# A change to a kernel

A Trainium2 kernel in raw Bass. Each change is traced through the code before it is run; then its result is given, and at the end why.

## The inputs

From the reference program:

~~~python
D_MODEL = 2048
BATCH = 1
SEQ = 256
DEPTH = 2
DEC_BATCH = 8
DEC_SEQ = 8
PAST_LEN = 2048
PAGE_SIZE = 128
N_META = 16
N_EVEN = (DEPTH + 1) // 2
N_ODD = DEPTH // 2
D_A = D_MODEL // 2
H_A = 8
BS_A = D_A // H_A
CONV_A = 4
C_RG = 8.0
D_B = D_MODEL // 2
H_B = 8
DK_B = D_B // H_B
DV_B = D_B // H_B
CHUNK_B = 64
LB_FLOOR = 1e-30
D_C = D_MODEL // 2
GROUP_C = 16
G_C = D_C // GROUP_C
P_C = 64
D_FF = ((8 * D_MODEL // 3 + 127) // 128) * 128
CONV_F = 3
EPS = 1e-6
EVEN_SPLITS = (D_A, D_A, D_B, D_B, D_B, D_B)
EVEN_SPLIT_IDX = tuple(int(v) for v in np.cumsum(EVEN_SPLITS)[:-1])
kernel_name = "hybrid_rglru_hgrn2_s5_convffn_step"
F32 = jnp.float32
~~~

The reference program's inputs, by name, type and shape:

~~~text
x_prompt: float32 [1, 256, 2048]
x_sample: float32 [8, 8, 2048]
state_a_conv: float32 [1, 8, 3, 1024]
state_a_h: float32 [1, 8, 1024]
state_b_S: float32 [1, 8, 8, 128, 128]
state_c_re: float32 [1, 8, 64, 64]
state_c_im: float32 [1, 8, 64, 64]
state_ffn_conv: float32 [2, 8, 2, 5504]
meta_tokens: float32 [16, 2048]
g_mix: float32 [2, 2048]
w_in_e: float32 [1, 2048, 6144]
conv_a_w: float32 [1, 4, 1024]
conv_a_b: float32 [1, 1024]
w_ra: float32 [1, 8, 128, 128]
b_ra: float32 [1, 8, 128]
w_ia: float32 [1, 8, 128, 128]
b_ia: float32 [1, 8, 128]
lam_a: float32 [1, 1024]
lb_logits: float32 [1, 1024]
gn_b: float32 [1, 1024]
w_out_e: float32 [1, 2048, 2048]
w_in_c: float32 [1, 2048, 1024]
lam_re: float32 [1, 64, 64]
lam_im: float32 [1, 64, 64]
log_dt: float32 [1, 64]
bmat_re: float32 [1, 64, 64, 16]
bmat_im: float32 [1, 64, 64, 16]
cmat_re: float32 [1, 64, 16, 64]
cmat_im: float32 [1, 64, 16, 64]
d_skip: float32 [1, 1024]
w_glu_v: float32 [1, 1024, 2048]
w_glu_g: float32 [1, 1024, 2048]
g_ffn: float32 [2, 2048]
w_up: float32 [2, 2048, 5504]
w_gate: float32 [2, 2048, 5504]
conv_f_w: float32 [2, 3, 5504]
conv_f_b: float32 [2, 5504]
w_down: float32 [2, 5504, 2048]
g_final: float32 [2048]
~~~

## The kernel

This version passes the check below. Parts that the changes do not touch are left out, as marked.

~~~python
import numpy as np
import concourse.bass as bass
from concourse import mybir
from contextlib import ExitStack
F32 = mybir.dt.float32
F32R = mybir.dt.float32r
U32 = mybir.dt.uint32
ALU = mybir.AluOpType
ACT = mybir.ActivationFunctionType
ds = bass.ds
P = 128
D = 2048
DC = D // P
META, SEQ = 16, 256
TP = META + SEQ
NS, LS = 8, 8
T = TP + NS * LS
# ... lines 18 to 29 left out
CH = 16
STEP = 4
BLK = 1 + CH + NS
XW = STEP * BLK
QUARTER = PAIRS // 4
DEAD = META - 2
PCH = TP // CH
LEVELS = (0, 1, 2, 4, 8, 16, 32, 64, 128, 256)
SUB = 32
NLV = len(LEVELS)
LVR, LVT = 16, NLV
# ... lines 41 to 44 left out
AVW = 2 * P + CH
CREDIT = 4
BANK_CREDIT = 3
# ... lines 48 to 63 left out
        self.eng, self.sem, self.base, self.k, self.i, self.per = eng, sem, 0, 0, None, 0
# ... lines 65 to 80 left out
    def enter(self, i, per, first=0):
        self.base += self.k - first * per
        self.k, self.i, self.per = 0, i, per
# ... lines 84 to 87 left out
class Phase:
    def __init__(self, name, bodies, tiles, groups, banks, tile0, group0):
        self.name, self.bodies, self.tiles, self.groups, self.banks = name, bodies, tiles, groups, banks
# ... lines 91 to 95 left out
    def group(self, i, r):
        return i * self.groups + (self.group0 + r)
# ... lines 98 to 125 left out
def build(nc, a, o):
    PH, _ = plan()
    ctx = ExitStack()
    with ctx:
        def sb(name, shape, dt=F32):
            return ctx.enter_context(nc.sbuf_tensor(name, shape, dt))
        def sem(name):
            return ctx.enter_context(nc.semaphore(name))
        X = sb("X", [P, DC, T])
# ... lines 135 to 138 left out
        ident = sb("ident", [P, P])
# ... lines 140 to 150 left out
        def place(name, shape, at, dt=F32):
            t = nc.alloc_sbuf_tensor_at(name, shape, dt, offset=arena + at)
            size = 4 * int(np.prod(shape[1:]))
            assert arena + at + size <= nc.sbuf_usable_end, (name, arena + at + size - nc.sbuf_usable_end)
            return t, at + size + (-size % 32)
        act, at_h = place("act", [P, 16, 2, T], 0, F32R)
        h, at_u = place("h", [P, DC, 2, T], at_h, F32R)
        def union(at, *items):
            out = []
            for name, shape in items:
                t, at = place(name, shape, at)
# ... lines 162 to 174 stand in the diff
        ENDS = (AV[:, 0, 2 * P:2 * P + CH], AV[:, 1, P:P + CH])
        QS_PAST = (QS[:, 0:160].rearrange("p (q x) -> p q x", x=40)[:, :, 0:LS], QS[:, 152:248].rearrange("p (q x) -> p q x", x=24)[:, :, 0:LS])
        sqj, tsq, tss, DG = union(0, ("sqj", [P, 3, 4, D // 4]), ("tsq", [P, 3, 4]), ("tss", [P, 4]), ("DG", [P, 3, P]))
        XC, RT = union(14 * slot_bytes, ("XC", [P, T]), ("RT", [P, T]))
        UPW = 2 + TP + NS * (2 + LS)
        UP, CV, GT, AC, SF, NCF, srow, orow = union(
            at_u, ("UP", [P, UPW]), ("CV", [P, UPW]), ("GT", [P, T]), ("AC", [P, T]),
            ("SF", [P, NS * 2, FFC]), ("NCF", [P, 1 + NS, 2, FFC]), ("srow", [P, 6, P]), ("orow", [P, 7, P]))
        BT, BX, st5 = union(0, ("BT", [P, 8, STEP, 2, P]), ("BX", [P, 2, 8, P]), ("st5", [P, NS, 2, PAIRS]))
        cq, = union(14 * slot_bytes, ("cq", [P, PAIRS, C5]))
        cp, = union(at_u + 11424, ("cp", [P, PAIRS, C5]))
        m0, m1 = union(0, ("m0", [P, 2, 2 * QUARTER * BLK]), ("m1", [P, 2, 2 * QUARTER * BLK]))
# ... lines 187 to 202 left out
        skip5, = union(at_u + 4 * (8 * STEP * XW + STEP * 8 * 2 * C5), ("skip5", [P, 8, C5]))
        tw5, = union(at_u + 11424, ("tw5", [P, 2, PAIRS]))
        r5, CN, io5, Bn = union(at_f, ("r5", [PAIRS, 16, P]), ("CN", [P, 2, 8, P5]), ("io5", [2 * PAIRS, NS, P]),
                                ("Bn", [P, 2, PAIRS, C5]))
        CX, = union(at_f, ("CX", [P, 2, 8, P]))
        CTs5 = (CT1, CT2, CT3, CT4)
        GS, VT = union(at_u, ("GS", [P, T]), ("VT", [P, T]))
        yo, = union(at_h, ("yo", [P, 3, D]))
        yg, sql, rs3 = union(at_u, ("yg", [P, 2, T]), ("sql", [P, T]), ("rs3", [P, 3]))
        wide = [ctx.enter_context(nc.psum_tensor(f"banks{4 * i}", [P, 4, 512], F32)) for i in range(2)]
        bank = [wide[i // 4][:, i % 4, :] for i in range(8)]
# ... lines 214 to 219 stand in the diff
        landed = [sem(f"landed{s}") for s in range(RING)]
        rounded = sem("rounded")
        split = sem("split")
        used = sem("used")
        evac = sem("evac")
# ... lines 225 to 239 left out
        lv_ready, lv_done, lv_taken = sem("lv_ready"), sem("lv_done"), sem("lv_taken")
        ks_end, tvm, masks_made, qs_zero = sem("ks_end"), sem("tvm"), sem("masks_made"), sem("qs_zero")
        conv_in, ct, xc, gates, gates_read = sem("conv_in"), sem("ct"), sem("xc"), sem("gates"), sem("gates_read")
        aa, th, t_in, mu, b_ready, ga, oa = sem("aa"), sem("th"), sem("t_in"), sem("mu"), sem("b_ready"), sem("ga"), sem("oa")
# ... lines 244 to 249 stand in the diff
        up_in, cv0, cv2, gelu, prod = sem("up_in"), sem("cv0"), sem("cv2"), sem("gelu"), sem("prod")
        sf_in, sf_t, sf_c = sem("sf_in"), sem("sf_t"), sem("sf_c")
        nc_t, nc_c, nc_v = sem("nc_t"), sem("nc_c"), sem("nc_v")
        in5, a5v, a5a, t5, x5, x5a, x5v, st_in = (sem(n) for n in ("in5", "a5v", "a5a", "t5", "x5", "x5a", "x5v", "st_in"))
# ... lines 254 to 261 left out
        sql_made, sums, mean_inv, root, by_dve, by_act = (
            sem(n) for n in ("sql_made", "sums", "mean_inv", "root", "by_dve", "by_act"))
# ... lines 264 to 276 left out
        def x_columns(eng, g):
            xp, xsm = a["x_prompt"][0], a["x_sample"].rearrange("s t d -> (s t) d")
            cols = slice(g * (D // 4), (g + 1) * (D // 4))
            for t, r0, r1, src in ((0, 0, META, a["meta_tokens"]), (0, META, P, xp[0:P - META]), (1, 0, P, xp[P - META:2 * P - META]),
                                   (2, 0, META, xp[2 * P - META:SEQ]), (2, META, META + NS * LS, xsm)):
                eng.dma_start(xin[r0:r1, t, cols], src[:, cols]).then_inc(x_in[g], 16)
# ... lines 283 to 290 left out
        def padded(t, start, pitch):
            return t[:, start:start + NS * pitch].rearrange("p (s w) -> p s w", w=pitch)
        def samples(t):
            return t[:, TP:T].rearrange("p (s w) -> p s w", w=LS)
        def decays(h):
            if h == 1:
# ... lines 297 to 302 stand in the diff
            n = -(-level_cols(h) // SUB)
            return [*range(n // 4 * 4, n), *range(n // 4 * 4)]
        def halves_of(t, h, half):
            return t.rearrange("p (b two w) -> p b two w", two=2, w=h)[:, :, half, :]
        EM_AT = {1: 0, 2: 168, 4: 252, 8: 294, 16: 311, 32: 319, 64: 323}
        XAs, CTs = padded(XA, 3 + TP, 3 + LS), padded(CT, 3 + TP, 3 + LS)
        UPs, CVs = padded(UP, 2 + TP, 2 + LS), padded(CV, 2 + TP, 2 + LS)
        OUT_T = (META, META + P, T - P)
        PIECES = [(t, slice(64 if t == 2 else 0, P), slice(c, c + D // 2)) for t in (0, 1, 2) for c in (0, D // 2)]
# ... lines 312 to 328 left out
        def into_blocks(eng, first, second, plane):
            for g in range(2):
                rowsl = slice(g * P5, (g + 1) * P5)
# ... lines 332 to 344 left out
        def _(e):
            e.dma_start(ident[:], a["c_ident"]).then_inc(consts_in, 16)
# ... lines 347 to 390 left out
            for n, (done, k) in enumerate(((by_dve, 0), (by_act, 2), (by_dve, 1), (by_act, 3), (by_dve, 4), (by_act, 5))):
                t, rowsl, cols = PIECES[k]
                e.wait_ge(done, n // 2 + 1)
                e.dma_start(ys[:, cols] if t == 2 else yp[t * P:(t + 1) * P, cols], yo[rowsl, t, cols]).then_inc(out_dma, 16)
        @block.scalar
        def _(e):
            sc = nc.scalar
            def round_tile(ph, i, j):
                e.wait_ge(landed[j % RING], (ph.slot_use(i, j) + 1) * 16)
                e.wait_ge(used, ph.tile(i, j) + 1 + RING)
                sc.activation(wh[:, j % RING, :], raw[:, j % RING, :], ACT.Copy).then_inc(rounded, 1)
            def hi_of_x(ph, i, r, g, c):
                e.wait_ge(evac, ph.group(i, r) + 1 + BANK_CREDIT)
                sc.activation(part(h, c, 0), one(X, c), ACT.Copy, scale=prm[:, ds(c + g, 1)]).then_inc(h_hi, 1)
# ... lines 405 to 412 left out
            def row_columns(q):
# ... lines 414 to 416 left out
                sc.activation(prm[:, c0:c0 + w], RB[q % 4][:, 0:w], ACT.Copy).then_inc(rows_c, 1)
            def round_first(j):
                e.wait_ge(landed[j], 16)
                sc.activation(wh[:, j, :], raw[:, j, :], ACT.Copy).then_inc(rounded, 1)
            row_columns(0)
            e.wait_ge(rows_c, 1)
            for g in range(4):
                for c in range(4 * g, 4 * g + 4):
                    e.wait_ge(x_t, c + 1)
                    sc.activation(h[:, c, 0, :], XB[c % 6][:, 0:T], ACT.Copy, scale=col("g_mix", c)).then_inc(h_hi, 1)
# ... lines 427 to 444 left out
            def head(i, ended):
                n = i + 1
                for j in range(12):
# ... lines 448 to 452 left out
                    if j == 1:
                        e.wait_ge(evac, ph.group(i, 0) + 1 + BANK_CREDIT)
                        sc.activation(FM[:], FZ[:], ACT.Sigmoid).then_inc(sg, 1)
                        sc.activation(K[:, 0:T], FZ[:], ACT.Sigmoid, scale=-1.0).then_inc(sk, 1)
                    if j == 7:
# ... lines 458 to 463 stand in the diff
                        e.wait_ge(lv_ready, i * LVR + 6)
                        for r in range(2):
                            c0 = TP + r * 4 * LS
# ... lines 467 to 475 stand in the diff
                        e.wait_ge(gates, n)
                        sc.activation(RT[:], BM[0][:, 0:T], ACT.Sigmoid, bias=dcol("b_ra", i))
                        sc.activation(IG[:], BM[1][:, 0:T], ACT.Sigmoid, bias=dcol("b_ia", i)).then_inc(gates_read, 1)
                        e.wait_ge(gates_read, n)
                        sc.activation(AA[:], RT[:], ACT.Exp, scale=tiny[:, 0, ds(i, 1)]).then_inc(aa, 1)
                        sc.activation(CT[:, 0:T], RT[:], ACT.Tanh, scale=tiny[:, 0, ds(i, 1)]).then_inc(th, 1)
                    if j == 11:
                        e.wait_ge(t_in, n)
                        sc.activation(RT[:], RT[:], ACT.Sqrt, scale=-1.0).then_inc(mu, 1)
                        e.wait_ge(past_read, n)
# ... lines 486 to 493 stand in the diff
            def states_stored(i):
                e.wait_ge(s_done, i * NS + 2 * NS)
                e.wait_ge(sr_copied, i + 1)
                e.dma_start(o["p_b_S"][0, 0, ds(i, 1)].rearrange("a k v -> k (a v)"), SR[:]).then_inc(s_out, 16)
                e.dma_start(o["s_b_S"][0, :, ds(i, 1)].rearrange("s a k v -> k s (a v)"), SS[:]).then_inc(s_out, 16)
            def output_taken(i):
                e.wait_ge(inter, i + 2)
                sc.activation(OB[:], BO[:, 0:T], ACT.Copy)
                sc.activation(W[:], BO[:, 0:T], ACT.Square).then_inc(oo, 1)
            def end_of(i, j):
                n = i + 1
                if j == 0:
# ... lines 506 to 512 stand in the diff
                    e.wait_ge(oa, n)
                    sc.activation(part(act, i * 2, 0), HH[:], ACT.Copy).then_inc(act_hi, 1)
                if j == 5:
                    e.wait_ge(oinv, n)
                    sc.activation(SB[:], SB[:], ACT.Sqrt).then_inc(osq, 1)
                if j == 6:
                    e.wait_ge(ob, n)
                    sc.activation(part(act, i * 2 + 1, 0), OB[:], ACT.Copy).then_inc(act_hi, 1)
# ... lines 521 to 545 left out
            def store_rows(src, parts, dst_p, dst_s):
                for q, r0, n, whose, to in parts:
                    dst = dst_p if whose == "p" else dst_s
                    e.dma_start(dst[to:to + n], src[r0:r0 + n, q, :]).then_inc(out_dma, 16)
            def past_copied(l, qs):
                for q in qs:
                    w = min(P, 688 - q * P)
                    e.wait_ge(sf_t, l * 6 + q + 1)
                    sc.activation(SF.rearrange("p a f -> p (a f)")[:, q * P:q * P + w], TB[q % 4][:, 0:w], ACT.Copy).then_inc(sf_c, 1)
            def last_copied(l, qs):
                for q in qs:
                    w = min(P, 774 - q * P)
                    e.wait_ge(nc_t, 3 + l * 7 + q + 1)
                    sc.activation(orow[0:w, q, :], TB[q % 4][0:w, 0:P], ACT.Copy).then_inc(nc_c, 1)
            with e.Fori(2, 4) as i:
                wout(i)
            for q in range(3):
                w = (P, 216 - P, 72)[q]
                e.wait_ge(nc_t, q + 1)
                sc.activation(orow[0:w, q, :], TB[q][0:w, 0:P], ACT.Copy).then_inc(nc_c, 1)
# ... lines 566 to 576 left out
            def to_tokens(ph, i, j):
                r = j % 2
                if j >= 2:
                    e.wait_ge(evac, ph.group(i, r) + 1 + BANK_CREDIT)
                    e.wait_ge(y_t, i * 2 + (r + 1))
                    sc.activation(yg[:, r, :], one(X, i * 2 + r), ACT.Copy, scale=prm[:, ds(i * 2 + (COL["g_final"] + r), 1)]).then_inc(yg_done, 1)
# ... lines 583 to 586 left out
            def ffn(l, gnext):
                for p, (f0, n) in enumerate(PARTS):
                    ph = PH[f"up{l}{p}"]
                    cc = l * FFC + f0
                    def up(i, first=False):
                        for j in range(4):
# ... lines 593 to 603 left out
                            if j == 3:
                                e.wait_ge(prod, i + (cc + 1))
                                sc.activation(part(act, i, 0), AC[:], ACT.Copy).then_inc(act_hi, 1)
# ... lines 607 to 642 left out
            def poles(b, j):
# ... lines 644 to 653 left out
                if (b, j) == (4, 0):
                    e.wait_ge(t5, 2)
                    for r in range(2):
                        for hb in range(2):
                            for g in range(2):
                                rowsl = slice(g * P5, (g + 1) * P5)
# ... lines 660 to 662 left out
                    sc.activation(st5.rearrange("p s r k -> p (s r k)"), bank[2], ACT.Copy).then_inc(c0_made, 1)
# ... lines 664 to 668 left out
            for i in range(4):
                for j in range(4):
# ... lines 671 to 680 left out
                    if (i, j) in BX_COPIED:
                        k = BX_COPIED.index((i, j))
                        for b in range(4):
                            r, hb = b // 2, b % 2
                            e.wait_ge(bt_t, 4 * k + b + 1)
                            sc.activation(BT[:, 4 * hb:4 * hb + 4, k, r, :], bank[3 + b].rearrange("p (j n) -> p j n", j=4),
                                          ACT.Copy).then_inc(bt_c, 1)
            for j in range(8):
                e.wait_ge(x5, j + 1)
                take_x(lambda to, x: sc.activation(to, x, ACT.Copy), j).then_inc(x5a, 1)
            e.wait_ge(ct4_zero, 1)
            for g in range(2):
                rowsl = slice(g * P5, (g + 1) * P5)
# ... lines 694 to 700 left out
            sc.activation(SCt[:, :, :, 0:PCH:4], SC[:, 0:PCH:4].rearrange("p c r q -> p r q c"), ACT.Copy).then_inc(fourth, 1)
            sc.activation(fin5[:, 0], SC[:, PCH - 1], ACT.Copy).then_inc(fin_made, 1)
# ... lines 703 to 705 left out
            def ends(u):
                q = slice(u * QUARTER, (u + 1) * QUARTER)
                sc.activation(sp5[:, u % SPREAD_RING, :, :, 3, :], SCt[:, :, q, 0:CH], ACT.Copy).then_inc(ends5, 1)
            for u in range(SPREAD_RING):
                ends(u)
            for k in range(8):
# ... lines 712 to 720 left out
                sc.activation(act[:, k, 0, :], ys, ACT.Copy).then_inc(act_hi, 1)
# ... lines 722 to 734 left out
            for b, (s0, n) in enumerate(((0, 4), (4, 4), (8, 1))):
                e.wait_ge(fs_t, b + 1)
                sc.activation(io5o[:, s0:s0 + n, :].rearrange("p s n -> p (s n)"), TB[b][0:2 * PAIRS, 0:n * P], ACT.Copy).then_inc(fs_c, 1)
# ... lines 738 to 760 left out
            for k in (2, 3, 5):
                t, rowsl, cols = PIECES[k]
                sc.activation(yo[rowsl, t, cols], yo[rowsl, t, cols], ACT.Copy, scale=rs3[rowsl, t:t + 1]).then_inc(by_act, 1)
# ... lines 764 to 766 left out
        def _(e):
# ... lines 768 to 774 left out
            with e.Fori(0, HEADS) as i:
                n = i + 1
                e.dma_start(WR[:, 0, :], a["w_ra"][0, ds(i, 1)].rearrange("a k n -> k (a n)")).then_inc(wr_in, 16)
                e.dma_start(WR[:, 1, :], a["w_ia"][0, ds(i, 1)].rearrange("a k n -> k (a n)")).then_inc(wr_in, 16)
# ... lines 779 to 783 left out
                e.wait_ge(evac, PH["head"].group(i, 1) + 1 + BANK_CREDIT)
                e.wait_ge(inter, i + 1)
                gp.tensor_tensor(QF[:], Q[:], FM[:], ALU.mult).then_inc(lv_ready, 1)
                for s in range(1, NLV - 1):
# ... lines 788 to 790 left out
                    if h < 128:
                        q, k = halves_of(QF[:, 0:cols], h, 1), halves_of(K[:, 0:cols], h, 0)
                        gp.tensor_tensor(q, q, by(0), ALU.mult).then_inc(lv_ready, 1)
                        gp.tensor_tensor(k, k, by(1), ALU.mult).then_inc(lv_ready, 1)
                    else:
                        gp.tensor_tensor(K[:, 0:P], K[:, 0:P], decays(h)[:, 1:2].to_broadcast([P, P]), ALU.mult).then_inc(lv_ready, 1)
                    if s == 6:
                        e.wait_ge(s_done, i * NS + NS)
                        e.wait_ge(s_out, i * 32 + 16)
                        f = decays(8)[:, 2 * PCH:2 * PCH + NS]
                        ends = st.mark(gp.tensor_tensor(FE[:], f, ones[:, 0:NS], ALU.mult))
                        e.dma_start(SS[:], a["state_b_S"][0, :, ds(i, 1)].rearrange("s a k v -> k s (a v)")).then_inc(ss_in, 16)
                e.wait_ge(lv_done, i * NLV + NLV)
                e.wait_ge(lv_ready, i * LVR + LVR)
# ... lines 805 to 812 stand in the diff
                gp.tensor_tensor(IG[:, 1:T], IG[:, 1:T], RT[:, 1:T], ALU.mult).then_inc(b_ready, 1)
                st.leave(HEADS)
            def squares(ph, groups, norm):
                e.wait_ge(ms_done, norm)
                st.then(gp.memset(ssq[:], 0.0))
                bodies = ph.bodies - (norm == 4)
                with e.Fori(0, bodies) as i:
                    st.enter(i, 2)
                    for r in range(2):
                        e.wait_ge(evac, ph.group(i, groups[r]) + 1 + BANK_CREDIT)
# ... lines 823 to 825 left out
                if norm == 4:
                    e.wait_ge(evac, ph.group(bodies, groups[0]) + 1 + BANK_CREDIT)
# ... lines 828 to 856 left out
            at = lambda n: (AP5[:, 1, n], AP5[:, 2, n])
# ... lines 858 to 871 left out
            e.wait_ge(evac, PH["win"].group(0, 0) + BANK_CREDIT)
            e.wait_ge(out_dma, 16 * (STORES_A + STORES_F))
            gp.memset(U5[:], 0.0).then_inc(u5_zero, 1)
            gp.tensor_tensor(skip5[:], eye5[:].unsqueeze(1).to_broadcast([P, 8, C5]),
                             prm[:, COL["d_skip"]:COL["d_skip"] + 8].unsqueeze(2).to_broadcast([P, 8, C5]), ALU.mult).then_inc(skip_made, 1)
            st.then(gp.memset(BX[:], 0.0))
            for g in range(2):
                rowsl = slice(g * P5, (g + 1) * P5)
# ... lines 880 to 883 left out
            for k in range(1, STEP):
# ... lines 885 to 890 left out
                for g in range(2):
                    rowsl = slice(g * P5, (g + 1) * P5)
# ... lines 893 to 903 left out
            for j0 in (0, 4):
# ... lines 905 to 908 left out
                if j0 == 0:
                    e.wait_ge(evac, PH["glu"].group(0, 0) + BANK_CREDIT)
# ... lines 911 to 918 left out
        def _(e):
# ... lines 920 to 939 left out
            v.memset(tiny[:, 11, 2:3], 0.0).then_inc(evac, BANK_CREDIT)
            v.memset(tiny[:, 11, 3:4], 0.0).then_inc(inter, 1)
            v.memset(tiny[:, 11, 4:5], 0.0).then_inc(s_done, NS)
# ... lines 943 to 947 left out
            v.memset(AL[:], 0.0)
            v.memset(QS[:], 0.0).then_inc(qs_zero, 1)
            e.wait_ge(consts_in, 16)
            for w in EM_AT:
                n = P // (2 * w)
                at = EM_AT[w]
                st.then(v.tensor_reduce(EM[:, at:at + n], halves_of(ident[:], w, 0), mybir.AxisListType.X, ALU.add))
                v.tensor_copy(EM[:, at + n:at + 2 * n], EM[:, at:at + n])
                if w <= 8:
                    n3 = 40 // w if w < 8 else 1
                    v.tensor_copy(EM[:, at + 2 * n:at + 2 * n + n3], EM[:, at:at + n3])
# ... lines 959 to 967 stand in the diff
                v.tensor_tensor(wl[:, j, :], raw[:, j, :], wh[:, j, :].bitcast(F32), ALU.subtract).then_inc(split, 1)
            for c in range(DC):
                e.wait_ge(h_hi, c + 1)
                v.tensor_copy(X[:, c, :], XB[c % 6][:, 0:T])
# ... lines 972 to 976 left out
            v.tensor_reduce(tss[:, 0:2], tsq[:, 0:2, :], mybir.AxisListType.X, ALU.add)
            st.then(v.tensor_reduce(tss[0:80, 2:3], tsq[0:80, 2:3, :], mybir.AxisListType.X, ALU.add))
# ... lines 979 to 982 left out
            v.memset(K[:, T:3 * P], 0.0).then_inc(once, 1)
# ... lines 984 to 1014 left out
            def take(i, dst, r):
                multiplied(ph, i, 2 * r + 1)
                v.tensor_tensor(dst, bank[ph.bank(r)][:, 0:T], rs[:], ALU.mult).then_inc(evac, 1)
                e.wait_ge(evac, ph.group(i, r) + 1 + BANK_CREDIT)
            def head(i, ended):
                n = i + 1
                def level(s):
# ... lines 1022 to 1031 left out
                    elif h < P:
                        nb = P // (2 * h)
                        pairs = AT01.rearrange("p c (b two w) -> p c b two w", two=2, w=h)[:, :, :, 1, :]
                        own = EM[:, EM_AT[h]:EM_AT[h] + 2 * nb].bitcast(U32).rearrange("p (c b) -> p c b", c=2).unsqueeze(3)
                        ins = v.copy_predicated(pairs, own.to_broadcast([P, 2, nb, h]), src[:, 0:P].rearrange("p (c b w) -> p c b w", c=2, w=h))
                        if h <= 8:
                            cols = level_cols(h) - 2 * P
                            nb = cols // (2 * h)
                            at = EM_AT[h] + P // h
# ... lines 1041 to 1049 left out
                for j in range(12):
                    if ended and j == 0:
                        end_of(i - 1, -1)
                    if j == 2:
                        e.wait_ge(sk, n)
                        st.then(v.tensor_scalar(FM[:], FM[:], tiny[:, 2, ds(i, 1)], tiny[:, 1, ds(i, 1)], ALU.mult, ALU.add))
                        v.tensor_scalar(K[:, 0:T], K[:, 0:T], tiny[:, 2, ds(i, 1)], None, ALU.mult).then_inc(gated, 1)
# ... lines 1057 to 1071 left out
                    if j == 7:
# ... lines 1073 to 1075 left out
                        v.tensor_tensor(XAs[:, :, 3:3 + LS], samples(pv), samples(rs), ALU.mult).then_inc(evac, 1)
# ... lines 1077 to 1088 left out
                        v.scalar_tensor_tensor(out=samples(XC), in0=XAs[:, :, 0:LS], scalar=dcol("conv_a_w", i),
                                               in1=CTs[:, :, 0:LS], op0=ALU.mult, op1=ALU.add).then_inc(xc, 1)
                    if j == 9:
                        take(i, GB[:], 4)
                    if j == 9:
                        e.wait_ge(sbg, n)
                        st.then(v.scalar_tensor_tensor(out=GB[:], in0=GB[:], scalar=dcol("gn_b", i), in1=SB[:],
                                                       op0=ALU.mult, op1=ALU.mult))
                    if j == 10:
                        e.wait_ge(th, n)
                        st.then(v.tensor_tensor(RT[:], AA[:], AA[:], ALU.mult))
# ... lines 1100 to 1109 stand in the diff
            def end_of(i, j):
                n = i + 1
                if j == -1:
                    take(i, GA[:], 5)
                if j == 1:
                    e.wait_ge(b_ready, n)
                    h0 = prm[:, COL["a_h"]:COL["a_h"] + 64].rearrange("p (s c) -> p s c", c=HEADS)[:, :, ds(i, 1)].rearrange("p s c -> p (s c)")
                    st.then(v.tensor_tensor(HH[:, 0:NS], AA[:, TP:T:LS], h0, ALU.mult))
                    st.then(v.tensor_tensor(IG[:, TP:T:LS], IG[:, TP:T:LS], HH[:, 0:NS], ALU.add))
                    st.then(v.memset(AA[:, TP:T:LS], 0.0))
# ... lines 1120 to 1123 left out
                    v.tensor_tensor(HH[:], HH[:], GA[:], ALU.mult).then_inc(oa, 1)
                if j == 2:
                    chain(i)
                if j == 3:
                    e.wait_ge(act_hi, i * 2 + 1)
                    v.tensor_tensor(part(act, i * 2, 1), HH[:], part(act, i * 2, 0).bitcast(F32), ALU.subtract).then_inc(act_lo, 1)
                if j == 5:
                    e.wait_ge(oms, n)
                    st.then(v.tensor_scalar(SB[:], BO[:, 0:T], 1.0 / P, EPS, ALU.mult, ALU.add))
                    v.reciprocal(SB[:], SB[:]).then_inc(oinv, 1)
                if j == 6:
                    e.wait_ge(osq, n)
                    st.then(v.tensor_tensor(OB[:], OB[:], SB[:], ALU.mult))
                    v.tensor_tensor(OB[:], OB[:], GB[:], ALU.mult).then_inc(ob, 1)
                    e.wait_ge(act_hi, i * 2 + 2)
                    v.tensor_tensor(part(act, i * 2 + 1, 1), OB[:], part(act, i * 2 + 1, 0).bitcast(F32), ALU.subtract).then_inc(act_lo, 1)
# ... lines 1140 to 1144 left out
            def add_to_x(ph, i, r, j, b=None):
                c = i * 2 + r
                multiplied(ph, i, j)
                v.tensor_tensor(one(X, c), one(X, c), bank[ph.bank(r) if b is None else b][:, 0:T], ALU.add).then_inc(evac, 1)
# ... lines 1149 to 1234 left out
            def ffn(l, gnext, norm_next):
                for p, (f0, n) in enumerate(PARTS):
# ... lines 1237 to 1240 left out
                    def up(i, first=False):
                        for j in range(4):
# ... lines 1243 to 1250 left out
                            if j == 1:
# ... lines 1252 to 1254 left out
                                v.tensor_tensor(UPs[:, :, 2:2 + LS], samples(pv), samples(rs), ALU.mult).then_inc(evac, 1)
# ... lines 1256 to 1265 left out
                            if j == 3:
                                multiplied(ph, i, 3)
                                v.tensor_tensor(GT[:], bank[1][:, 0:T], rs[:], ALU.mult).then_inc(evac, 1)
                                e.wait_ge(evac, ph.group(i, 1) + 1 + BANK_CREDIT)
                                e.wait_ge(gelu, i + (cc + 1))
                                v.tensor_tensor(AC[:, 0:TP], GT[:, 0:TP], CV[:, 0:TP], ALU.mult)
                                v.tensor_tensor(samples(AC), samples(GT), CVs[:, :, 0:LS], ALU.mult).then_inc(prod, 1)
# ... lines 1273 to 1307 left out
            for i in range(ph.bodies):
                for j in range(4):
# ... lines 1310 to 1319 left out
                    if j % 2:
# ... lines 1321 to 1324 left out
                        ins.then_inc(evac, 1)
# ... lines 1326 to 1331 left out
            def scan_pairs(u0, u1):
# ... lines 1333 to 1335 left out
                for i in range(1, 4):
# ... lines 1337 to 1344 left out
                    else:
                        v.tensor_tensor(SC[:, :, :, q].rearrange("p c r q -> p r q c"), cur[:, :, :, 0:PCH], m(m0)[:, :, :, 0:PCH], ALU.add)
                        v.tensor_tensor(cur[:, :, :, PCH:n], cur[:, :, :, PCH:n], m(m0)[:, :, :, PCH:n], ALU.add).then_inc(scan5, u1 - u0)
# ... lines 1348 to 1352 left out
            group = SC[:, 1:PCH].rearrange("p (g m) r q -> p r g m q", m=4)
# ... lines 1354 to 1406 left out
            with e.Fori(0, ph.bodies) as i:
                st.enter(i, 2)
                for j in range(4):
                    if j % 2:
# ... lines 1411 to 1413 left out
                        v.tensor_tensor(one(X, c), one(X, c), VT[:], ALU.add).then_inc(evac, 2)
# ... lines 1415 to 1419 left out
            e.wait_ge(evac, PH["down12"].group(7, 1) + 1 + BANK_CREDIT)
            v.tensor_tensor(sql[:], X[:, DC - 1, :], X[:, DC - 1, :], ALU.mult).then_inc(sql_made, 1)
# ... lines 1422 to 1426 left out
            for k in (0, 1, 4):
                t, rowsl, cols = PIECES[k]
                v.tensor_scalar(yo[rowsl, t, cols], yo[rowsl, t, cols], rs3[rowsl, t:t + 1], None, ALU.mult).then_inc(by_dve, 1)
        @block.tensor
        def _(e):
# ... lines 1432 to 1446 left out
            def free(ph, i, r):
                e.wait_ge(evac, ph.group(i, r) + (1 + BANK_CREDIT - ph.banks))
# ... lines 1449 to 1452 left out
            def mean_squares(n):
                e.wait_ge(ssq_added, n * DC)
                pe.matmul(BO[:, 0:T], ones[:], ssq[:], start=True, stop=True).then_inc(ms_done, 1)
# ... lines 1456 to 1461 left out
            def rows_turned(q):
                w = (80, 86, 86, 86, 86, 88, 64, 96, 96)[q]
                pe.transpose(RB[q % 4][:, 0:w], rows[0:w, q, :], ident[0:w, 0:w]).then_inc(rows_t, 1)
# ... lines 1465 to 1467 left out
            for c in range(DC):
# ... lines 1469 to 1472 left out
                for t in range(3):
                    n = (P, P, T - 2 * P)[t]
                    ins = pe.transpose(XB[c % 6][:, t * P:t * P + n], xin[0:n, t, c * P:(c + 1) * P], ident[0:n, 0:n])
                ins.then_inc(x_t, 1)
            ph = ph_head = PH["head"]
            def level(i, s):
                h, out = LEVELS[s], BA[s % 2]
                if s == 0:
                    e.wait_ge(evac, ph_head.group(i, 1) + 1 + BANK_CREDIT)
# ... lines 1482 to 1487 stand in the diff
                if h < SUB:
                    for b in key_blocks(h):
                        t0, p0 = b * SUB, b * SUB % P
                        w = min(SUB, level_cols(h) - t0)
                        if h == 0:
                            ins = pe.matmul(out[p0:p0 + SUB, t0:t0 + w], K[:, t0:t0 + SUB], Q[:, t0:t0 + w], start=True, stop=True)
                        else:
                            ins = pe.matmul(out[p0:p0 + SUB, t0 // 2:(t0 + w) // 2].rearrange("p (b w) -> p b w", w=h), K[:, t0:t0 + SUB],
                                            halves_of(QF[:, t0:t0 + w], h, 1), start=True, stop=True)
# ... lines 1497 to 1506 left out
            def head(i, ended):
                n = i + 1
                for j in range(12):
# ... lines 1510 to 1530 left out
                    if j == 10:
                        past_states(i)
                    if ended:
                        end_of(i - 1, j)
                    if j == 7:
# ... lines 1536 to 1545 stand in the diff
                        pe.matmul(BM[0][:, 0:T], WR[:, 0, :], XC[:], start=True, stop=True)
                        pe.matmul(BM[1][:, 0:T], WR[:, 1, :], XC[:], start=True, stop=True).then_inc(gates, 1)
            def past_states(i):
                e.wait_ge(tv_copied, i + 1)
                e.wait_ge(ss_in, (i + 1) * 16)
                e.wait_ge(past_q, i + 1)
                for r in range(2):
                    for q in range(4):
                        ins = pe.matmul(BO[32 * q:32 * q + 32, 0:P], QS[:, r * P + 32 * q:r * P + 32 * q + 32], SS[:, 4 * r + q, :],
                                        start=r == 0, stop=r == 1)
                ins.then_inc(past_read, 1)
# ... lines 1557 to 1566 stand in the diff
                    e.wait_ge(lv_taken, n * LVT)
                    e.wait_ge(tv_copied, n)
# ... lines 1569 to 1575 stand in the diff
                    e.wait_ge(tk_copied, n)
                    e.wait_ge(tvm, n)
                    e.wait_ge(oo, n)
                    if isinstance(i, int):
# ... lines 1580 to 1589 stand in the diff
                    e.wait_ge(oo, n)
                    if not isinstance(i, int):
                        e.wait_ge(s_done, n * NS + NS)
                    pe.matmul(BO[:, 0:T], ones[:], W[:], start=True, stop=True).then_inc(oms, 1)
            head(0, False)
# ... lines 1595 to 1613 left out
            e.wait_ge(evac, ph.group(0, 0) + BANK_CREDIT - 2)
            early(ph, 0, keys_turned)
            e.wait_ge(evac, ph.group(0, 0) + BANK_CREDIT - 1)
# ... lines 1617 to 1620 left out
            e.wait_ge(evac, ph.group(0, 0) + BANK_CREDIT)
# ... lines 1622 to 1635 left out
            def past_turned(l, qs):
                for q in qs:
# ... lines 1638 to 1640 left out
                    pe.transpose(TB[q % 4][:, 0:w], srow[0:w, q, :], ident[0:w, 0:w]).then_inc(sf_t, 1)
            def last_turned(l, qs):
                flat = NCF.rearrange("p s r f -> p (s r f)")
                for q in qs:
# ... lines 1645 to 1647 left out
                    pe.transpose(TB[q % 4][0:w, 0:P], flat[:, q * P:q * P + w], ident[:]).then_inc(nc_t, 1)
# ... lines 1649 to 1651 left out
            for q, src in enumerate((flatn[:, 0:P], flatn[:, P:216], hlast.rearrange("p s c -> p (s c)"))):
                pe.transpose(TB[q][0:src.shape[1], 0:P], src, ident[:]).then_inc(nc_t, 1)
# ... lines 1654 to 1698 left out
            def ffn(l):
                split_h = DC * (2 if l == 0 else 4)
                for p, (f0, n) in enumerate(PARTS):
                    ph = PH[f"up{l}{p}"]
                    def up(i, first=False):
                        for j in range(4):
                            if l == 1 and first and j == 0:
                                e.wait_ge(evac, ph.group(0, 0) + BANK_CREDIT - 2)
# ... lines 1707 to 1766 left out
            e.wait_ge(evac, PH["glu"].group(0, 0) + BANK_CREDIT - 2)
            e.wait_ge(bt_c, 4 * STEP)
            for j in range(8):
                if j == 1:
                    e.wait_ge(k_spread, 1)
                    e.wait_ge(evac, PH["glu"].group(0, 0) + BANK_CREDIT)
# ... lines 1773 to 1869 left out
~~~

## The check

Each version is built for the chip and then run in the instruction-level simulator with its race detector on. The run must end, and the outputs must be finite and agree with the reference within bounds. A version can fail by a data race, a semaphore race, a deadlock, NaN or inf, wrong values, a read of memory that it has not written, or a refusal by the build. The simulator fills memory that was never written with NaN and refuses most reads of bytes that still belong to an earlier tile.

## Change 1, to the kernel above

~~~diff
--- before.py
+++ after.py
@@ -162,13 +162,13 @@
                 out.append(t)
             return out
         xin, rows = union(at_u, ("xin", [P, 3, D]), ("rows", [P, 9, P]))
-        (XA, CT, IG, AA, HH, GA, Q, FZ, V, GB, SB, K, FM, QF, W, OB, TK, TV, TVM, WR, SS, SR, FE, FT, AV, AL, EM, M4, SEL, OT, QS) = union(
+        (XA, CT, IG, AA, HH, GA, Q, FZ, V, GB, SB, K, FM, QF, W, OB, TK, TV, TVM, WR, SS, SR, FE, FT, AV, AL, EM, M2, SEL, OT, QS, K2, V2) = union(
             at_u, ("XA", [P, 363]), ("CT", [P, 363]), ("IG", [P, T]), ("AA", [P, T]), ("HH", [P, T]), ("GA", [P, T]),
             ("Q", [P, T]), ("FZ", [P, T]), ("V", [P, T]), ("GB", [P, T]), ("SB", [P, T]), ("K", [P, 3 * P]),
-            ("FM", [P, T]), ("QF", [P, T]), ("W", [P, T]), ("OB", [P, T]), ("TK", [P, 3, P]), ("TV", [P, 3, P]),
-            ("TVM", [P, NS // 2, P]), ("WR", [P, 2, P]), ("SS", [P, NS, P]), ("SR", [P, P]), ("FE", [P, NS]),
-            ("FT", [P, 368]), ("AV", [P, 2, AVW]), ("AL", [P, T - 2 * P]), ("EM", [P, 339]), ("M4", [P, NS // 2]), ("SEL", [P, 8 * LS]), ("OT", [P, P]),
-            ("QS", [P, 2 * P]))
+            ("FM", [P, T]), ("QF", [P, T]), ("W", [P, T]), ("OB", [P, T]), ("TK", [P, 3, P]), ("TV", [P, 4, P]),
+            ("TVM", [P, 2, P]), ("WR", [P, 2, P]), ("SS", [P, NS, P]), ("SR", [P, P]), ("FE", [P, NS]),
+            ("FT", [P, 368]), ("AV", [P, 2, AVW]), ("AL", [P, T - 2 * P]), ("EM", [P, 339]), ("M2", [P, 2]), ("SEL", [P, 8 * LS]), ("OT", [P, P]),
+            ("QS", [P, 2 * P]), ("K2", [P, P]), ("V2", [P, P]))
         slot_bytes = 2 * T * 4
         AT01 = AV[:, :, 0:P]
         AX = AV[:, 0, P:2 * P]
@@ -214,6 +214,7 @@
         BA = (bank[3], bank[4])
         BM = (bank[5], bank[6])
         BO = bank[7]
+        UPDATE = (BM[0][:, 0:2 * P], BM[1][:, 0:2 * P], BO[:, 0:2 * P], BA[0][:, P:3 * P])
         XB = (*bank[1:5], bank[6], bank[0])
         RB = (bank[5], bank[3], bank[4], bank[6])
         TB = bank[4:8]
@@ -244,6 +245,7 @@
         kt, tk_copied = sem("kt"), sem("tk_copied")
         vt, tv_copied, sr_copied = sem("vt"), sem("tv_copied"), sem("sr_copied")
         past_read, past_copied_out, past_q = sem("past_read"), sem("past_copied_out"), sem("past_q")
+        v_paired, k_paired = sem("v_paired"), sem("k_paired")
         u_ready, s_done, inter = sem("u_ready"), sem("s_done"), sem("inter")
         sbg, oo, oms, oinv, osq, ob = sem("sbg"), sem("oo"), sem("oms"), sem("oinv"), sem("osq"), sem("ob")
         wr_in, ss_in, s_out = sem("wr_in"), sem("ss_in"), sem("s_out")
@@ -297,6 +299,9 @@
                 return FM[:, 0:T]
             at, n = DECAYS[h]
             return FT[:, at:at + n]
+        def by_pairs(t):
+            x = t[:, 2 * P:2 * P + 4 * LS]
+            return bass.AP(x.tensor, x.offset, [list(x.ap[0]), [2 * LS, 4], [1, 4 * LS]])
         def level_cols(h):
             return T if h <= 4 else TP if h == 8 else TP - CH
         def key_blocks(h):
@@ -458,6 +463,9 @@
                         e.wait_ge(conv_in, n)
                         sc.activation(CT[:, 0:360], XA[:, 3:363], ACT.Identity, scale=dcol("conv_a_w", i, 24),
                                       bias=dcol("conv_a_b", i)).then_inc(ct, 1)
+                    if j == 6:
+                        e.wait_ge(evac, ph.group(i, 2) + 1 + BANK_CREDIT)
+                        sc.activation(V2[:].rearrange("p (g x) -> p g x", g=4), by_pairs(V), ACT.Copy).then_inc(v_paired, 1)
                     if j == 8:
                         if not ended:
                             e.wait_ge(qs_zero, 1)
@@ -467,9 +475,11 @@
                             ins = sc.activation(QS_PAST[r], QF[:, c0:c0 + 4 * LS].rearrange("p (q w) -> p q w", q=4), ACT.Copy)
                         ins.then_inc(past_q, 1)
                         e.wait_ge(vt, n)
-                        sc.activation(TV[:, 0:2, :], BO[:, 0:256].rearrange("p (a n) -> p a n", a=2), ACT.Copy)
-                        sc.activation(TV[0:80, 2, :], BO[0:80, 256:384], ACT.Copy).then_inc(tv_copied, 1)
+                        sc.activation(TV[:, 0:3, :], BO[:, 0:384].rearrange("p (a n) -> p a n", a=3), ACT.Copy)
+                        sc.activation(TV[0:80, 3, :], BO[0:80, 384:512], ACT.Copy).then_inc(tv_copied, 1)
                     if j == 9:
+                        e.wait_ge(lv_ready, i * LVR + 9)
+                        sc.activation(K2[:].rearrange("p (g x) -> p g x", g=4), by_pairs(K), ACT.Copy).then_inc(k_paired, 1)
                         e.wait_ge(evac, ph.group(i, 4) + 1 + BANK_CREDIT)
                         sc.activation(SB[:], GB[:], ACT.Sigmoid).then_inc(sbg, 1)
                     if j == 10:
@@ -486,8 +496,7 @@
                         sc.activation(OT[:], BO[:, 0:P], ACT.Copy).then_inc(past_copied_out, 1)
             def keys_taken(i):
                 e.wait_ge(kt, i + 1)
-                sc.activation(TK[:, 0:2, :], BM[0][:, 0:256].rearrange("p (a n) -> p a n", a=2), ACT.Copy)
-                sc.activation(TK[0:80, 2, :], BM[0][0:80, 256:384], ACT.Copy).then_inc(tk_copied, 1)
+                sc.activation(TK[:], BM[0][:, 0:384].rearrange("p (a n) -> p a n", a=3), ACT.Copy).then_inc(tk_copied, 1)
             def gate_made(i):
                 e.wait_ge(evac, ph_head.group(i, 5) + 1 + BANK_CREDIT)
                 sc.activation(GA[:], GA[:], ACT.Gelu_apprx_tanh).then_inc(ga, 1)
@@ -506,7 +515,7 @@
                     keys_taken(i)
                     gate_made(i)
                 if j == 1:
-                    e.wait_ge(u_ready, i * 3 + 3)
+                    e.wait_ge(u_ready, i + 1)
                     e.wait_ge(s_out, i * 32 + 16)
                     sc.activation(SR[:], BA[0][:, 0:P], ACT.Copy).then_inc(sr_copied, 1)
                 if j == 2:
@@ -805,8 +814,8 @@
                 gp.tensor_tensor(K[:, 0:TP - CH], K[:, 0:TP - CH], decays(CH)[:, PCH - 1:PCH].to_broadcast([P, TP - CH]), ALU.mult)                     .then_inc(ks_end, 1)
                 st.need(ends)
                 e.wait_ge(tv_copied, n)
-                gp.tensor_tensor(TVM[0:80], TV[0:80, 2:3, :].to_broadcast([80, NS // 2, P]),
-                                 M4[0:80].unsqueeze(2).to_broadcast([80, NS // 2, P]), ALU.mult).then_inc(tvm, 1)
+                gp.tensor_tensor(TVM[:], TV[:, 2:3, :].to_broadcast([P, 2, P]), M2[:].unsqueeze(2).to_broadcast([P, 2, P]), ALU.mult) \
+                    .then_inc(tvm, 1)
                 e.wait_ge(gates_read, n)
                 st.then(gp.tensor_tensor(IG[:], IG[:], XC[:], ALU.mult))
                 e.wait_ge(mu, n)
@@ -959,9 +968,9 @@
             for j in range(4):
                 v.tensor_copy(SEL[:, j * LS:(j + 1) * LS], ident[:, 40 * j:40 * j + LS])
                 v.tensor_copy(SEL[:, (4 + j) * LS:(5 + j) * LS], ident[:, 24 * (j + 1):24 * (j + 1) + LS])
-            for r0, u0 in ((0, 0), (32, 2), (64, 4)):
-                own = ident[r0:r0 + 32, CH + u0 * LS:CH + (u0 + 4) * LS].rearrange("p (m w) -> p m w", w=LS)
-                ins = v.tensor_reduce(M4[r0:r0 + 32], own, mybir.AxisListType.X, ALU.add)
+            own = ident[:].rearrange("p (g m w) -> p m g w", g=4, w=LS)
+            for m in range(2):
+                ins = v.tensor_reduce(M2[:, m:m + 1], own[:, 2 + m], mybir.AxisListType.XY, ALU.add)
             ins.then_inc(masks_made, 1)
             def split_first(j):
                 e.wait_ge(rounded, j + 1)
@@ -1100,10 +1109,10 @@
                         v.scalar_tensor_tensor(out=RT[:], in0=RT[:], scalar=1.0, in1=CT[:, 0:T], op0=ALU.add, op1=ALU.mult) \
                             .then_inc(t_in, 1)
             def chain(i):
-                e.wait_ge(u_ready, 3 * i + 3)
+                e.wait_ge(u_ready, i + 1)
                 e.wait_ge(inter, i + 2)
                 for u in range(NS):
-                    kv, at = (BM[0], u) if u < 2 else (BM[1], u - 2) if u < 6 else (BO, u - 6)
+                    kv, at = UPDATE[u // 2], u % 2
                     v.scalar_tensor_tensor(out=SS[:, u, :], in0=SS[:, u, :], scalar=FE[:, u:u + 1],
                                            in1=kv[:, at * P:(at + 1) * P], op0=ALU.mult, op1=ALU.add) \
                         .then_inc(s_done, 1)
@@ -1482,6 +1491,8 @@
                     e.wait_ge(gated, i + 1)
                 else:
                     e.wait_ge(lv_ready, i * LVR + min(2 * s - 1, LVR))
+                if s == 0:
+                    e.wait_ge(s_done, i * NS + NS)
                 if s >= 2:
                     e.wait_ge(lv_taken, i * LVT + (s - 1))
                 key = lambda k: K[:, k * P:(k + 1) * P]
@@ -1536,10 +1547,11 @@
                         if ended:
                             e.wait_ge(oinv, i)
                         e.wait_ge(evac, ph.group(i, 2) + 1 + BANK_CREDIT)
-                        for k in range(3):
-                            w = min(P, T - k * P)
-                            ins = pe.transpose(BO[0:w, k * P:(k + 1) * P], V[:, k * P:k * P + w], ident[:])
-                        ins.then_inc(vt, 1)
+                        for k in range(2):
+                            pe.transpose(BO[:, k * P:(k + 1) * P], V[:, k * P:(k + 1) * P], ident[:])
+                        pe.transpose(BO[0:T - 2 * P, 3 * P:4 * P], V[:, 2 * P:T], ident[:])
+                        e.wait_ge(v_paired, n)
+                        pe.transpose(BO[:, 2 * P:3 * P], V2[:], ident[:]).then_inc(vt, 1)
                     if j == 9:
                         e.wait_ge(xc, n)
                         e.wait_ge(wr_in, n * 32)
@@ -1557,10 +1569,10 @@
             def keys_turned(i):
                 e.wait_ge(ks_end, i + 1)
                 e.wait_ge(gates_read, i + 1)
-                for k in range(3):
-                    w = min(P, T - k * P)
-                    ins = pe.transpose(BM[0][0:w, k * P:(k + 1) * P], K[:, k * P:k * P + w], ident[:])
-                ins.then_inc(kt, 1)
+                for k in range(2):
+                    pe.transpose(BM[0][:, k * P:(k + 1) * P], K[:, k * P:(k + 1) * P], ident[:])
+                e.wait_ge(k_paired, i + 1)
+                pe.transpose(BM[0][:, 2 * P:3 * P], K2[:], ident[:]).then_inc(kt, 1)
             def end_of(i, j):
                 n = i + 1
                 if j == 0:
@@ -1569,7 +1581,7 @@
                     e.wait_ge(past_copied_out, n)
                     pe.matmul(BO[:, 0:TP], TV[:, 0, :], AV[:, 0, :], start=True, stop=False)
                     pe.matmul(BO[:, P:TP], TV[:, 1, :], AV[:, 1, 0:P + CH], start=False, stop=True)
-                    pe.matmul(BO[:, 2 * P:T], TV[0:80, 2, :], AL[0:80], start=False, stop=True, skip_group_check=True)
+                    pe.matmul(BO[:, 2 * P:T], TV[0:80, 3, :], AL[0:80], start=False, stop=True, skip_group_check=True)
                     ins = pe.matmul(BO[:, TP:T], OT[:], SEL[:], start=False, stop=True, skip_group_check=True)
                     ins.then_inc(inter, 1)
                 if j == 1:
@@ -1580,10 +1592,10 @@
                         e.wait_ge(oinv, n)
                     for k, rn in enumerate((P, P, CH)):
                         pe.matmul(BA[0][:, 0:P], TK[0:rn, k, :], TV[0:rn, k, :], start=k == 0, stop=k == 2)
-                    for out, r0, rn, m0, mn in ((BM[0], 0, 32, 0, 2), (BM[1], 32, 32, 0, 4), (BO, 64, 16, 2, 2)):
-                        ins = pe.matmul(out[:, 0:mn * P], TK[r0:r0 + rn, 2, :],
-                                        TVM[r0:r0 + rn, m0:m0 + mn, :].rearrange("p m v -> p (m v)"), start=True, stop=True)
-                        ins.then_inc(u_ready, 1)
+                    for g in range(4):
+                        rowsl = slice(32 * g, 32 * g + 32)
+                        ins = pe.matmul(UPDATE[g], TK[rowsl, 2, :], TVM[rowsl].rearrange("p m v -> p (m v)"), start=True, stop=True)
+                    ins.then_inc(u_ready, 1)
                 if j == 3:
                     e.wait_ge(sr_copied, n)
                 if j == 5:
~~~

### Trace

1. Hunks in order.
- Allocation: TV becomes [P,4,P], TVM [P,2,P], M4 becomes M2 [P,2], and K2 and V2 [P,P] are appended.
- UPDATE names BM[0][:, 0:256], BM[1][:, 0:256], BO[:, 0:256], BA[0][:, 128:384], which are banks 5, 6, 7, 3.
- Semaphores v_paired and k_paired are new.
- by_pairs is an overlapping view with steps 16 and 1 and counts 4 and 32.
- Scalar: V2 copy at j 6, wider TV copy, K2 copy at j 9, one TK copy, u_ready wait i+1.
- Pool: TVM is built on 128 partitions.
- Vector: M2 masks; chain waits u_ready i+1 and reads UPDATE.
- Tensor: level 0 waits s_done; V and K transposes use V2 and K2; the prompt tail uses TV plane 3; four 32-row updates share one u_ready.

2. Is by_pairs in range and right? TP = 272 and T = 336. Group g covers columns 256+16g to 287+16g: 256..287, 272..303, 288..319, 304..335. The last column is 335, inside V (336) and K (384). The second 16 columns of group g are 272+16g..287+16g, which are samples 2g and 2g+1. Group 0 starts with prompt columns 256..271, so rows 0:16 of TK and TV plane 2 still serve the CH = 16 term of SR.

3. Do the masks fit? ident as (g m w) with g=4, w=8 gives m=4. own[:, 2] sums columns 32g+16..32g+23, and own[:, 3] sums 32g+24..32g+31. So M2[:, 0] is 1 on sample 2g's rows and M2[:, 1] on sample 2g+1's. XY over [P,4,8] gives [P,1]. UPDATE[u//2] with at = u%2 matches: u=0 bank 5 first half, u=5 bank 7 second half, u=7 bank 3 columns 256:384.

4. Is K final when K2 copies it? The copy waits `lv_ready, i * LVR + 9`. The count is 1 for QF, then two per step with h < 128: h=1 gives 3, h=2 gives 5, h=4 gives 7, h=8 gives 9, h=64 gives 15, h=128 gives 16 = LVR. level_cols is T for h up to 4, 272 at 8, and 256 afterwards. Samples are finished at 7 and columns 256:272 at 9, taking the omitted `cols` to be level_cols(h). The ks_end product touches 0:256 only. K2 therefore reads finished columns.

5. Who orders reuse of K2 and V2? PE reads V2 before vt, and the scalar queue waits `vt, n` at j 8 before the next V2 write. PE reads K2 before kt, and keys_taken waits `kt, i + 1` before the next j 9. The vector rewrite of V follows a later PE product, and PE passed `v_paired, n` before that, so the scalar read of V is covered. The next writer of the K columns that K2 copies is scalar itself, after its wait on `kt, i + 1`, and PE passed `k_paired, i + 1` before kt.

6. Can the new waits hang? At j 6 scalar needs group 2, tiles 4 and 5. The same queue at j 9 already needs group 4, tiles 8 and 9, so the spacing is gentler. The j 9 wait needs PE level 4. The level schedule is left out; j 8 already needs lv_ready 6, so level 3 is reached by then. No cycle shows in the printed lines.

7. Are transposed bytes all written? BO gets 0:128, 128:256, 384:512 on 80 rows, and 256:384 on 128 rows. Scalar reads three full planes, then rows 0:80 of 384:512. BM[0] has three full planes before the TK copy. TV[0:80, 3] meets AL[0:80]. Nothing unwritten is read. BO ends at column 512, which fills one 2 KiB bank exactly.

8. Are the four updates legal? Row slices start at 0, 32, 64 and 96, allowed tile positions, each output is 256 fp32 in one bank, and the four banks differ. Update 3 shares bank 3 with SR. Its start=True clears has_written bits, but the SR group has ended at k=2, so its data stays.

9. Is bank 3 protected from the next head? Level 0 writes BA[0]. It waits `s_done, i * NS + NS`; the initial credit is 8, so for i=0 it passes at once, and for i=1 it needs 16, all of chain(0). SR's copy is covered by `sr_copied, n` at j 3. For BO, the oms product waits `s_done, n * NS + NS` inside the loop; in the peeled end the waits around oinv put the update after it. The bank use straight after the last head is left out.

10. Do u_ready counts agree? One increment per head, and both printed waits are i+1. PE matmuls complete in order, so the increment on update 3 covers SR and all four. Omitted lines cannot be checked.

11. Who reads bank 3 after u_ready? Scalar: `e.wait_ge(u_ready, i + 1)`, `e.wait_ge(s_out, i * 32 + 16)`, then `sc.activation(SR[:], BA[0][:, 0:P], ACT.Copy).then_inc(sr_copied, 1)`. Vector: `e.wait_ge(u_ready, i + 1)`, `e.wait_ge(inter, i + 2)`, then u=6 and u=7 read BA[0][:, 128:256] and BA[0][:, 256:384]. Both take all four quadrants of bank 3. Is there an edge? In chain, nothing waits sr_copied. Scalar waits no s_done before the copy. The s_out wait belongs to earlier stores. inter precedes u_ready on PE and orders nothing here. Before the change chain read banks 5, 6 and 7 only, so SR had bank 3 to scalar alone.

12. Does a read against a read count? The Trainium skill's page on PSUM says any two of TensorE, ScalarE and VectorE on one bank × quadrant at once collide, reads against reads included and disjoint columns included, and colliding readers mostly get wrong data. So this pair is a bank conflict if no semaphore orders it. Whether the detector reports read against read is not stated; that is the main doubt.

13. Space: sizes padded to 32 bytes change by +512 (TV), -1024 (TVM), 0 (M2), +1024 (K2, V2), net +512. The total cannot be formed. WR now sits at at_u+26560..27584, still over `rows` (24576..29184) as before. EM, M2, SEL, AL and QS stay above 31 KiB, clear of xin and rows.

14. Weighing: arithmetic, masks, counts and reuse of the new buffers close. What stays open is bank 3, read by scalar for SR and by vector for samples 6 and 7. The forecast is a bank conflict reported as a race; if read pairs are not checked, the version likely passes.

Verdict before the run: it fails with a data race (chance of passing: 45 in 100).

### Result

The version failed with a data race.

~~~text
PsumBankConflict: PSUM bank conflict (core 0): PE WRITE(banks0) and the earlier PE WRITE(banks0) both use PSUM bank 3, partitions 0-31, and nothing orders them: the earlier instruction is PE instruction #490 and engine PE is only synchronized with PE instructions through #463. PSUM collision: two Tensor Engine matmuls from different row tiles (stationary operands at SBUF partitions 0 and 96, tiling mode 32x128) write the same PSUM bank quadrant (partitions 0-127 and 0-127) without ordering. The PE array runs different row tiles of one tiling mode concurrently; on trn2 this is NRT error 1004 (PSUM_COLLISION) at 4 or more fp32 columns per matmul and silently wrong sums at 1-2 columns.
Prior Instruction I-6435 :  PE Matmult out=[dt.float32@banks0_set+1536:[[2048, 128], [1, 128]]] in=[dt.float32@TV_70_set+256:[[512, 16], [1, 128]], dt.float32@TK_69_set+256:[[384, 16], [1, 128]]] start_tensor_calc=False stop_tensor_calc=True tile_size=(32, 128) tile_position=(0, 0) 
Current Instruction I-6439 :  PE Matmult out=[dt.float32@banks0_set+1664:[[2048, 128], [1, 256]]] in=[dt.float32@TVM_71_set+24576:[[256, 32], [1, 256]], dt.float32@TK_69_set+37120:[[384, 32], [1, 128]]] start_tensor_calc=True stop_tensor_calc=True tile_size=(32, 128) tile_position=(96, 0)  update:S[u_ready]++1
~~~

## Trying a fix

The message names two PE writes to bank 3 (`banks0`). The earlier one, I-6435 and PE instruction #490, writes 128 columns at element 1536, with 16 rows of `TK` and `TV` at tile position (0, 0): the k=2 product of SR. The current one, I-6439, writes 256 columns at element 1664, with 32 rows of `TK` and `TVM` at (96, 0): update 3, which carries `u_ready`. PE is synchronized with itself only through #463, and row tiles run concurrently. `BA[0][:, P:3 * P]` in `UPDATE` set this off; step 8 looked only at has_written bits. A PE wait on the SR product would order the writes. A separate bank ends the conflict too. `BA[1]`, bank 4, is free there: `lv_taken, n * LVT` precedes the updates, and the other three updates use banks 5, 6 and 7.

~~~diff
--- before.py
+++ after.py
@@ -215,5 +215,5 @@
         BM = (bank[5], bank[6])
         BO = bank[7]
-        UPDATE = (BM[0][:, 0:2 * P], BM[1][:, 0:2 * P], BO[:, 0:2 * P], BA[0][:, P:3 * P])
+        UPDATE = (BM[0][:, 0:2 * P], BM[1][:, 0:2 * P], BO[:, 0:2 * P], BA[1][:, 0:2 * P])
         XB = (*bank[1:5], bank[6], bank[0])
         RB = (bank[5], bank[3], bank[4], bank[6])
~~~

SR keeps bank 3 for itself, and each update has a bank of its own, so the row tile conflict and the pair of readers both go. The next head's level 1, which writes bank 4, follows the `s_done` wait of level 0 on the same queue. No count or size changes. The main risk is `TB[0]`, bank 4, after the last head: its wait is left out, but `TB[1]` to `TB[3]` likely need the same one. A pass is likely. Chance of passing: 84 in 100.

The patched version stopped with an error in the simulator.

~~~text
RuntimeError: I-7018: start=True matmul into banks4 clears the has_written bits of its PSUM bank on partitions 0-127 while an accumulation group is still open there (no stop=True yet): that group's next start=False matmul would overwrite its partial sums instead of accumulating
~~~

### A second try, on top of the first

The first fault, the row tile conflict in bank 3, is gone, but the first patch fell short. I-7018 is a start=True product into `banks4`, the tensor of banks 4 to 7, over partitions 0-127, where a group has no stop=True yet. The message names no bank. Likely it is update 3 of the peeled last end: `BA[1]` is bank 4, and after the loop `early(ph, 0, keys_turned)` and its neighbours open output groups before the last head's values exist, one of them likely in bank 4; those lines are left out. `lv_taken` guards only the level products. A bank free in both places would repair it. `BO` already takes update 2, has only the vector engine as reader by then, and has columns 256:512 spare. Row tiles 64 and 96 then share bank 7, so update 3 must wait for update 2's completion.

~~~diff
--- before.py
+++ after.py
@@ -215,5 +215,5 @@
         BM = (bank[5], bank[6])
         BO = bank[7]
-        UPDATE = (BM[0][:, 0:2 * P], BM[1][:, 0:2 * P], BO[:, 0:2 * P], BA[1][:, 0:2 * P])
+        UPDATE = (BM[0][:, 0:2 * P], BM[1][:, 0:2 * P], BO[:, 0:2 * P], BO[:, 2 * P:4 * P])
         XB = (*bank[1:5], bank[6], bank[0])
         RB = (bank[5], bank[3], bank[4], bank[6])
@@ -246,5 +246,5 @@
         vt, tv_copied, sr_copied = sem("vt"), sem("tv_copied"), sem("sr_copied")
         past_read, past_copied_out, past_q = sem("past_read"), sem("past_copied_out"), sem("past_q")
-        v_paired, k_paired = sem("v_paired"), sem("k_paired")
+        v_paired, k_paired, third_update = sem("v_paired"), sem("k_paired"), sem("third_update")
         u_ready, s_done, inter = sem("u_ready"), sem("s_done"), sem("inter")
         sbg, oo, oms, oinv, osq, ob = sem("sbg"), sem("oo"), sem("oms"), sem("oinv"), sem("osq"), sem("ob")
@@ -1595,5 +1595,9 @@
                     for g in range(4):
                         rowsl = slice(32 * g, 32 * g + 32)
+                        if g == 3:
+                            e.wait_ge(third_update, n)
                         ins = pe.matmul(UPDATE[g], TK[rowsl, 2, :], TVM[rowsl].rearrange("p m v -> p (m v)"), start=True, stop=True)
+                        if g == 2:
+                            ins.then_inc(third_update, 1)
                     ins.then_inc(u_ready, 1)
                 if j == 3:
~~~

Update 3 leaves bank 4, so no early group is disturbed. `third_update` rises once per head and is waited at n, which orders row tiles 64 and 96 in bank 7; update 2 is complete, so cleared bits cost nothing. Columns 256:512 end exactly at the bank's end, and `s_done` guards later use as for update 2. The new wait needs only earlier PE work. The risk is a further fault in the left-out last end, such as a wait on part of `s_done`. Chance of passing: 83 in 100.

The patched version passed the check.

The run confirms that update 3 in `BO`, behind the wait on `third_update`, clears both reported faults; the patched version was not run on a chip. It cures the fault and also takes chain's reads out of bank 3. It gives up the separate fourth bank and any overlap of updates 2 and 3. The second try guessed at left-out lines: that I-7018 is update 3 fits the pass, since only update 3 moved, and then the first try's "`BA[1]`, bank 4, is free there" was false. Which group was open stays unproven, and the wait was not tested alone.

## Why change 1 failed

The Trainium skill's page on PSUM decides the case: different row tiles may not write one bank × quadrant at the same time, and error 1004 comes at four or more fp32 columns, so a chip could meet the collision too. Before the change the updates had banks 5, 6 and 7, apart from SR. The second rule, from the same page: a start=True product clears the bits under a group still open in its bank, on the quadrants that it writes.

The trace in hindsight. The forecast was right, but by a cause that the run did not report. Step 12 rested on the scalar SR copy against chain's reads of bank 3; the reported pair is two PE writes. Step 8 falls short where it closes bank 3: "Its start=True clears has_written bits, but the SR group has ended". It weighed the bits and not the row tiles. Step 14's "What stays open is bank 3, read by scalar for SR and by vector" omits that pair.

The patched version takes chain's reads out of bank 3 as well. Steps 6, 9 and 10 rested partly on left-out lines, and the first try's run shows that such lines also limit which bank is free.

To carry over. When small-row matmuls are given new PSUM banks, list for each the start partition of its operands and its bank, including the short tail of a neighbouring accumulation, and require a wait or an explicit drain wherever two different row tiles of one tiling mode write one bank × quadrant. Then check that no accumulation group is still open in the new bank on the quadrants that a start=True product writes, in the loop and in its peeled ends.
